# A change to a kernel

A Trainium2 kernel in Tile. Each change is traced through the code before it is run; then its result is given, and at the end why.

## The inputs

From the reference program:

~~~python
D_MODEL = 1024
BATCH = 1
SEQ = 256
DEPTH = 2
HEAD_DIM = 64
A_WIDTH = D_MODEL // 2
A_HEADS = A_WIDTH // HEAD_DIM
DILATED_BRANCHES = ((128, 1), (512, 4), (2048, 16))
BLOCK = 128
B_WIDTH = D_MODEL // 2
B_GROUPS = 4
B_GROUP_CH = B_WIDTH // B_GROUPS
CHUNK = 128
C_WIDTH = D_MODEL // 2
CONV_WIDTH = 31
D_WIDTH = D_MODEL // 2
D_HEADS = D_WIDTH // HEAD_DIM
N_BUCKETS = 32
MAX_DISTANCE = 2048
N_GROUPS = 4
EXPERTS_PER_GROUP = 4
N_EXPERTS = N_GROUPS * EXPERTS_PER_GROUP
EXPERT_TOP_K = 2
D_EXPERT = D_MODEL // 2
EPS = 1e-6
NEG = -1e30
N_EVEN = (DEPTH + 1) // 2
N_ODD = DEPTH // 2
DEPTH_2 = 1
GRID_W = 64
D_A = D_MODEL
A_BLOCKS = 16
A_BW = D_A // A_BLOCKS
CONV_W = 4
RG_C = 8.0
N_HEADS = 16
D_B = N_HEADS * HEAD_DIM
WIN_R = 8
WIN_C = 16
IN_SPLITS = (D_A, D_A, D_B, D_B, D_B, D_B, D_MODEL, D_MODEL)
IN_COLS = sum(IN_SPLITS)
_drawn_inputs = setup_inputs
def setup_inputs(seed=0):
    out = dict(first_inputs(seed))
    for name, value in second_inputs(seed + 1).items():
        if name != "x":
            out[name + "_2"] = value
    return out
def setup_inputs(seed=0):
    import zlib
    import numpy as np
    out = dict(_drawn_inputs(seed))
    spreads = {}
    factors = {'ev_gmlp_ln_g': 3.842,
     'ev_gmlp_ln_b': 8.0,
     'ev_b_s': 2.827,
     'od_b_dw': 7.937,
     'od_conv_ln_g': 2.678,
     'od_conv_ln_b': 8.0,
     'moe_b_group': 8.0,
     'moe_b_router': 8.0,
     'g_pre_2': 3.391,
     'b_r_f_2': 50.764,
     'b_i_f_2': 29.635,
     'b_r_b_2': 59.419,
     'b_i_b_2': 29.833,
     'rpb_2': 8.0,
     'g_final_2': 8.53,
     'conv_b_2': 4.234}
    for name, (base, spread) in spreads.items():
        noise = np.random.default_rng([zlib.crc32(name.encode()), seed]).standard_normal(out[name].shape)
        drawn = base * np.exp(spread * noise) if base else spread * noise
        out[name] = __import__('jax').numpy.asarray(drawn.astype(out[name].dtype))
    for name, factor in factors.items():
        out[name] = (out[name] * factor).astype(out[name].dtype)
    return out
~~~

## The kernel

This version passes the check below. Parts that the changes do not touch are left out, as marked.

~~~python
import math
from contextlib import ExitStack
import numpy as np
import concourse.bass as bass
import concourse.tile as tile
from concourse import mybir
from concourse._compat import with_exitstack
F32 = mybir.dt.float32
F32R = mybir.dt.float32r
BF = mybir.dt.bfloat16
I32 = mybir.dt.int32
AF = mybir.ActivationFunctionType
OP = mybir.AluOpType
AX = mybir.AxisListType
PSUM = bass.MemoryType.PSUM
P = 128
D = 1024
NT = 256
KD = D // P
EPS = 1e-6
NEG = -1e30
RING = 10
RING2 = 4
def _t5_bucket(dist):
    d = np.maximum(dist, 1).astype(np.float32)
    large = 16 + (np.log(d / 16) / np.log(2048 / 16) * 16).astype(np.int32)
    return np.where(dist < 16, dist, np.minimum(large, 31)).astype(np.int32)
def _ada(w):
    n = w.shape[1] // 256
    return w.reshape(KD, P, n, 256).transpose(2, 1, 0, 3)
def _ws(w):
    k, n = w.shape[0] // P, w.shape[1] // 256
    return w.reshape(k, P, n, 2, P).transpose(2, 1, 3, 0, 4)
def _ts(w):
    n = w.shape[1] // 512
    return w.reshape(2, 4, P, n, 512).transpose(3, 0, 2, 1, 4).reshape(2 * n, P, 4, 512)
def _col(v):
    return v.reshape(-1, P).T
COLS = {}
# ... lines 40 to 47 left out
NCOLS = _at
def _layout(i):
    A = {}
# ... lines 51 to 108 left out
def model(ctx: ExitStack, tc: tile.TileContext, A, out, stop=None):
    nc = tc.nc
    V, S, T, G = nc.vector, nc.scalar, nc.tensor, nc.gpsimd
    cst = ctx.enter_context(tc.tile_pool(name="cst", bufs=1))
    ringp = ctx.enter_context(tc.tile_pool(name="ring", bufs=RING2))
    ps = ctx.enter_context(tc.tile_pool(name="ps", bufs=2, space=PSUM))
    def bank(tag, name, shape=(P, 512), dt=F32):
        return ps.tile(list(shape), dt, name=name, tag=tag)
    plan, tiles = [], {}
    state = {"loaded": 0, "taken": 0, "freed": 0, "small": 0, "rings": ([], [])}
    def flat(ap):
        return ap.rearrange("p a b -> p (a b)") if len(ap.shape) == 3 else (
            ap.rearrange("p a b c -> p (a b c)") if len(ap.shape) == 4 else ap)
    def load():
        while state["loaded"] < len(plan):
            j = state["loaded"]
            small = j >= state["small"] or j % RING < RING2
            mine, n = state["rings"][small], RING2 if small else RING - RING2
            if len(mine) >= n and mine[-n] >= state["freed"]:
                break
            mine.append(j)
            w = (ringp if small else ringb).tile([P, 2048], F32, name="ring", tag="ring")
            nc.sync.dma_start(w, flat(plan[j]))
            tiles[j] = w
            state["loaded"] += 1
    def take():
        w = tiles.pop(state["taken"])
        state["taken"] += 1
        return w
    def free(n=1):
        state["freed"] += n
        load()
    def moe_plan(l):
        return [A[f"moe{l}"][e, t] for e in range(16) for t in range(6)]
    def some(n, a, b):
        return [A[n][t] for t in range(a, b)]
    plan += some("ada0", 0, 8) + some("ev_q", 0, 2) + some("ev_v", 0, 2) + some("ev_q", 2, 6) + some("ev_v", 2, 4)
    plan += some("ada0", 8, 24) + some("ev_o", 0, 4) + moe_plan(0)
    plan += some("ada1", 0, 8) + some("od_q", 0, 8) + some("od_v", 0, 2)
    plan += some("ada1", 8, 24) + some("od_o", 0, 4) + moe_plan(1)
    state["small"] = len(plan)
    plan += some("ada2", 0, 8) + some("b2_x", 0, 12) + some("b2_z", 0, 8) + some("b2_v", 0, 4)
    plan += some("b2_z", 8, 16) + some("ada2", 8, 12) + some("b2_z", 16, 24) + some("b2_o", 0, 4)
    cols = cst.tile([P, NCOLS], F32, name="cols")
    nc.sync.dma_start(cols, A["cols"])
    def col(n, k=None):
        a, w = COLS[n]
        return cols[:, a:a + w] if k is None else cols[:, a + k:a + k + 1]
    x = cst.tile([P, 2, D], F32, name="x")
    for t in range(2):
        nc.sync.dma_start(x[:, t], A["x"][t * P:(t + 1) * P])
    jp = cst.tile([P, P], F32, name="jp")
    G.iota(jp, pattern=[[1, P]], base=0, channel_multiplier=-1, allow_small_or_imprecise_dtypes=True)
    ident = cst.tile([P, P], F32, name="ident")
    V.tensor_scalar(ident, jp, 0.0, None, op0=OP.is_equal)
    eps = cst.tile([P, 1], F32, name="eps")
    V.memset(eps, EPS)
    ssq = cst.tile([P, 2, 2], F32, name="ssq")
    sel = cst.tile([P, P], F32, name="sel")
    V.memset(sel, 0.0)
    for j in range(4):
        V.memset(sel[32 * j:32 * j + 1, :], 1.0)
    identr = cst.tile([P, P], F32R, name="identr")
    V.tensor_copy(identr, ident)
    identb = cst.tile([P, P], BF, name="identb")
    V.tensor_copy(identb, ident)
    tri = cst.tile([P, P], BF, name="tri")
    V.tensor_scalar(tri, jp, 0.0, None, op0=OP.is_gt)
    onesb = cst.tile([P, P], BF, name="onesb")
    V.memset(onesb, 1.0)
    iota64 = cst.tile([P, 64], F32, name="iota64")
    G.iota(iota64, pattern=[[1, 64]], base=1, channel_multiplier=0, allow_small_or_imprecise_dtypes=True)
    slot = cst.tile([P, 1], F32, name="slot")
    for h in range(2):
        G.iota(slot[64 * h:64 * h + 64], pattern=[[0, 1]], base=1, channel_multiplier=1, allow_small_or_imprecise_dtypes=True)
    w4 = cst.tile([P, 4], F32, name="w4")
    G.iota(w4, pattern=[[-1, 4]], base=4, channel_multiplier=0, allow_small_or_imprecise_dtypes=True)
    par = cst.tile([P, 2, 4], F32, name="par")
    V.memset(par, 0.0)
    for i in range(2):
        V.memset(par[0:64, i, 2 * i:2 * i + 1], 1.0)
        V.memset(par[64:128, i, 2 * i + 1:2 * i + 2], 1.0)
    rbias = cst.tile([P, 2, 20], F32, name="rbias")
    sc_ = cst.tile([P, 16], F32, name="silu_c")
    S.activation(sc_, cols[:, 0:16], AF.Tanh, scale=0.5)
    V.scalar_tensor_tensor(sc_, sc_, 1.0, cols[:, 0:16], op0=OP.add, op1=OP.mult)
    V.tensor_scalar(sc_, sc_, 0.5, None, op0=OP.mult)
    def bcast(dst, src):
        n = dst.shape[0]
        G.dma_start(dst, bass.AP(tensor=src.tensor, offset=src.offset, ap=[[0, n], [1, src.shape[-1]]]))
    wk = ctx.enter_context(tc.tile_pool(name="wk", bufs=2))
    adap = ctx.enter_context(tc.tile_pool(name="ada", bufs=2))
    big = ExitStack()
    ctx.enter_context(big)
    ringb = big.enter_context(tc.tile_pool(name="ringb", bufs=RING - RING2))
    load()
    def ada_tile(ci, dst):
        w = take().rearrange("p (k n) -> p k n", k=KD)
        p = bank("A", "ada")
        for k in range(KD):
            j = k % 4
            T.matmul(p[32 * j:32 * j + 32, :256], sc_[:, 8 * ci + k:8 * ci + k + 1].to_broadcast([P, 32]),
                     w[:, k], start=k < 4, stop=k >= 4)
        S.activation(dst, p[:, :256], AF.Copy)
        free()
    def ada_cols(ci, n, dst):
        for t in range(n // 2):
            e = adap.tile([P, 512], F32, name="e", tag="e")
            ada_tile(ci, e[:, :256])
            for c in range(2):
                T.matmul(dst[:, 2 * t + c:2 * t + c + 1], e[:, c * P:c * P + P], sel[:, 0:1], start=True, stop=True)
    def ada_ab(ci, bsh, bsc, g, a, b):
        p = bank("B", "adac")
        ada_cols(ci, 8, p[:, 0:8])
        V.tensor_tensor(b, p[:, 0:8], col(bsh), op=OP.add)
        p = bank("B", "adac")
        ada_cols(ci, 8, p[:, 0:8])
        V.tensor_tensor(a, p[:, 0:8], col(bsc), op=OP.add)
        V.scalar_tensor_tensor(a, a, 1.0, col(g), op0=OP.add, op1=OP.mult)
    def ada_row(ci, row):
        for h in range(2):
            e = adap.tile([P, 512], F32, name="e", tag="e")
            ada_tile(ci, e[:, :256])
            ada_tile(ci, e[:, 256:])
            p = bank("B", "adar")
            T.matmul(p, sel, e, start=True, stop=True)
            V.tensor_tensor(row[:, h * 512:h * 512 + 512], p, row[:, h * 512:h * 512 + 512], op=OP.add)
    def ada_dup(ci, row):
        p = bank("B", "adar")
        for h in range(2):
            e = adap.tile([P, 512], F32, name="e", tag="e")
            ada_tile(ci, e[:, :256])
            ada_tile(ci, e[:, 256:])
            T.matmul(p[64 * h:64 * h + 64], sel[:, :64], e, start=True, stop=True)
        V.tensor_tensor(row, p, row, op=OP.add)
    mod = {}
    for n in ("a1_0", "b1_0", "a2_0", "b2_0", "a1_1", "b1_1", "a2_1", "b2_1", "a_2", "b_2"):
        mod[n] = cst.tile([P, 8], F32, name=n)
    g1row = cst.tile([P, D], F32, name="g1row")
    g2dup = cst.tile([P, 512], F32, name="g2dup")
    pools = {}
    def split(w):
        h = pools["hl"].tile([P, 1024], F32R, name="wh", tag="wh")
        l = pools["hl"].tile([P, 1024], F32R, name="wl", tag="wl")
        S.activation(h, w, AF.Copy)
        V.tensor_tensor(l, w, h.bitcast(F32), op=OP.subtract)
        return h, l
    def proj_ws(xh, xl, evac, yh=None, yl=None):
        w = take()
        for c in range(2):
            if c and yh is not None:
                xh, xl = yh, yl
            h, l = split(w[:, c * 1024:c * 1024 + 1024])
            p = bank("A", "pw")[:, :256]
            for k in range(KD):
                hk, lk = h[:, k * P:k * P + P], l[:, k * P:k * P + P]
                T.matmul(p, hk, xh[:, k], start=k == 0, stop=False)
                T.matmul(p, hk, xl[:, k], start=False, stop=False)
                T.matmul(p, lk, xh[:, k], start=False, stop=k == KD - 1)
            evac(c, p)
        free()
    def proj_ts(xh, xl, evac):
        p = [bank("A", "pt0"), bank("A", "pt1")]
        for kk in range(2):
            w = take()
            for q in range(2):
                h, l = split(w[:, q * 1024:q * 1024 + 1024])
                for c in range(2):
                    k = 4 * kk + 2 * q + c
                    hk, lk = h[:, c * 512:c * 512 + 512], l[:, c * 512:c * 512 + 512]
                    for t in range(2):
                        ts = slice(t * P, t * P + P)
                        T.matmul(p[t], xh[:, k, ts], hk, start=k == 0, stop=False)
                        T.matmul(p[t], xl[:, k, ts], hk, start=False, stop=False)
                        T.matmul(p[t], xh[:, k, ts], lk, start=False, stop=k == KD - 1)
            free()
        for t in range(2):
            evac(t, p[t])
    def rsqrt(dst, src, scale):
        n = list(src.shape)[1:]
        v = wk.tile([P] + n, F32, name="rv")
        i = wk.tile([P] + n, I32, name="ri")
        t = wk.tile([P] + n, F32, name="rt")
        V.tensor_scalar(v, src, scale, EPS, op0=OP.mult, op1=OP.add)
        V.tensor_scalar(i, v.bitcast(I32), 1, None, op0=OP.arith_shift_right)
        V.tensor_scalar(dst.bitcast(I32), i, -1.0, 1597463007.0, op0=OP.mult, op1=OP.add)
        for _ in range(3):
            V.tensor_tensor(t, dst, dst, op=OP.mult)
            V.scalar_tensor_tensor(t, t, -0.5, v, op0=OP.mult, op1=OP.mult)
            V.scalar_tensor_tensor(dst, t, 1.5, dst, op0=OP.add, op1=OP.mult)
    def square(t, hh):
        j = wk.tile([P, 512], F32, name="junk", tag="junk", bufs=1)
        S.activation(j, x[:, t, hh * 512:hh * 512 + 512], AF.Square, accum_out=ssq[:, t, hh:hh + 1])
    def norm_scale():
        ss = wk.tile([P, 2], F32, name="ss")
        rs = wk.tile([P, 2], F32, name="rs")
        V.tensor_tensor(ss, ssq[:, :, 0], ssq[:, :, 1], op=OP.add)
        rsqrt(rs, ss, 1.0 / D)
        return rs
    def norm(t_out):
        rs = norm_scale()
        for t in range(2):
            V.tensor_scalar(t_out[:, t], x[:, t], rs[:, t:t + 1], None, op0=OP.mult)
    def to_hT(tn, a, b, xh, xl):
        for k2 in range(4):
            p = bank("B", "tr")
            for c in range(2):
                for t in range(2):
                    k = 2 * k2 + c
                    T.transpose(p[:, c * 256 + t * P:c * 256 + t * P + P], tn[:, t, k * P:k * P + P], ident)
            for c in range(2):
                k = 2 * k2 + c
                f = wk.tile([P, NT], F32, name="hf")
                V.tensor_scalar(f, p[:, c * 256:c * 256 + 256], a[:, k:k + 1], b[:, k:k + 1], op0=OP.mult, op1=OP.add)
                S.activation(xh[:, k], f, AF.Copy)
                V.tensor_tensor(xl[:, k], f, xh[:, k].bitcast(F32), op=OP.subtract)
    def out_proj(oh, ol):
        for hh in range(2):
            def ev(t, p, hh=hh):
                tmp = wk.tile([P, 512], F32, name="t1")
                cs = slice(hh * 512, hh * 512 + 512)
                V.tensor_tensor(tmp, p, g1row[:, cs], op=OP.mult)
                V.tensor_tensor(x[:, t, cs], x[:, t, cs], tmp, op=OP.add)
                square(t, hh)
            proj_ts(oh, ol, ev)
    bcast(rbias.rearrange("p a b -> p (a b)"), A["rows"][0, 0:40])
    def moe_consts(l):
        a2, b2 = mod[f"a2_{l}"], mod[f"b2_{l}"]
        wr = cst.tile([P, KD, 20], F32, name="wr", tag="wr")
        lb = cst.tile([P, 20], F32, name="lb", tag="lb")
        G.dma_start(wr, A[f"rt{l}"])
        p = bank("A", "rbias")[:, :20]
        for k in range(KD):
            T.matmul(p, b2[:, k:k + 1].to_broadcast([P, P]), wr[:, k], start=k == 0, stop=k == KD - 1)
        V.tensor_tensor(lb, p, rbias[:, l], op=OP.add)
        V.tensor_tensor(wr, wr, a2[:, :, None].to_broadcast([P, KD, 20]), op=OP.mult)
        return wr, lb
    def moe(l, wr, lb):
        a2, b2 = mod[f"a2_{l}"], mod[f"b2_{l}"]
        with tc.tile_pool(name=f"moe{l}", bufs=1) as mp, tc.tile_pool(name=f"moew{l}", bufs=2) as mw:
            sm = lambda shape, n, dt=F32: mp.tile([P] + shape, dt, name=n)
            th = mp.tile([P, 2, D], F32R, name="th")
            tl = mp.tile([P, 2, D], F32R, name="tl")
            xT = mp.tile([P, KD, NT], F32, name="xT")
            for k2 in range(4):
                p = bank("B", "tr")
                for c in range(2):
                    for t in range(2):
                        k = 2 * k2 + c
                        T.transpose(p[:, c * 256 + t * P:c * 256 + t * P + P], x[:, t, k * P:k * P + P], ident)
                dst = xT[:, 2 * k2:2 * k2 + 2].rearrange("p a b -> p (a b)")
                if k2 % 2:
                    S.activation(dst, p, AF.Copy)
                else:
                    V.tensor_copy(dst, p)
            rs = norm_scale()
            lg = sm([2, 20], "lg")
            for t in range(2):
                pl = bank("A", "logits")[:, :20]
                for k in range(KD):
                    T.matmul(pl, xT[:, k, t * P:t * P + P], wr[:, k], start=k == 0, stop=k == KD - 1)
                V.scalar_tensor_tensor(lg[:, t], pl, rs[:, t:t + 1], lb, op0=OP.mult, op1=OP.add)
            w4b = w4[:, None, :].to_broadcast([P, 2, 4])
            def top(vals, n):
                m = sm([2], "m" + n)
                o = sm([2, 4], "o" + n)
                w = sm([2], "w" + n)
                V.tensor_reduce(m, vals, axis=AX.X, op=OP.max)
                V.tensor_tensor(o, vals, m[:, :, None].to_broadcast([P, 2, 4]), op=OP.is_equal)
                V.tensor_tensor(o, o, w4b, op=OP.mult)
                V.tensor_reduce(w, o, axis=AX.X, op=OP.max)
                V.tensor_tensor(o, o, w[:, :, None].to_broadcast([P, 2, 4]), op=OP.is_equal)
                return m, o
            gm, og = top(lg[:, :, 0:4], "g")
            le = sm([2, 4, 4], "le")
            for t in range(2):
                V.tensor_tensor(le[:, t], lg[:, t, 4:].rearrange("p (g e) -> p g e", g=4),
                                og[:, t, :, None].to_broadcast([P, 4, 4]), op=OP.mult)
            el = sm([2, 4], "el")
            V.tensor_reduce(el, le.rearrange("p t g e -> p t e g"), axis=AX.X, op=OP.add)
            m1, o1 = top(el, "1")
            e2 = sm([2, 4], "e2")
            V.scalar_tensor_tensor(e2, o1, -3e38, el, op0=OP.mult, op1=OP.add)
            mm2, o2 = top(e2, "2")
            se = sm([2, 4], "se")
            V.tensor_tensor(se, o1, o2, op=OP.add)
            Mb = sm([2, 16], "Mb", BF)
            for t in range(2):
                V.tensor_tensor(Mb[:, t].rearrange("p (g e) -> p g e", g=4), og[:, t, :, None].to_broadcast([P, 4, 4]),
                                se[:, t, None, :].to_broadcast([P, 4, 4]), op=OP.mult)
            pr = bank("A", "rank")[:, :48].rearrange("p (t n) -> p t n", t=3)
            T.matmul(pr[:, 0], tri, Mb[:, 0], start=True, stop=True)
            T.matmul(pr[:, 1], onesb, Mb[:, 0], start=True, stop=False)
            T.matmul(pr[:, 1], tri, Mb[:, 1], start=False, stop=True)
            T.matmul(pr[:, 2], onesb, Mb[:, 0], start=True, stop=False)
            T.matmul(pr[:, 2], onesb, Mb[:, 1], start=False, stop=True)
            r = sm([2, 16], "r")
            rb = sm([2, 16], "rb", BF)
            V.scalar_tensor_tensor(r, pr[:, 0:2], 1.0, Mb, op0=OP.add, op1=OP.mult)
            xb = sm([16], "xb")
# ... lines 409 to 423 left out
            V.tensor_tensor(ew[:, 1], mm2, m1, op=OP.subtract)
            S.activation(ew[:, 1], ew[:, 1], AF.Exp)
            V.tensor_scalar(ew[:, 0], ew[:, 1], 1.0, None, op0=OP.add)
            V.reciprocal(ew[:, 0], ew[:, 0])
            V.tensor_tensor(ew[:, 0], ew[:, 0], gw, op=OP.mult)
            V.tensor_tensor(ew[:, 1], ew[:, 1], ew[:, 0], op=OP.mult)
            ge = sm([2, 4], "ge")
            gates = sm([2, 16], "gates")
            for t in range(2):
                V.tensor_scalar(ge[:, t], o1[:, t], ew[:, 0, t:t + 1], None, op0=OP.mult)
                V.scalar_tensor_tensor(ge[:, t], o2[:, t], ew[:, 1, t:t + 1], ge[:, t], op0=OP.mult, op1=OP.add)
                V.tensor_tensor(gates[:, t].rearrange("p (g e) -> p g e", g=4), og[:, t, :, None].to_broadcast([P, 4, 4]),
                                ge[:, t, None, :].to_broadcast([P, 4, 4]), op=OP.mult)
            V.tensor_copy(rb, r)
            z = [[bank("C", "z"), bank("C", "z")], [bank("D", "z"), bank("D", "z")]]
            gc = sm([8], "gc")
            def gather(g, dst):
                oh = mw.tile([P, 2, 4, 64], F32R, name="oh")
                for t in range(2):
                    V.tensor_tensor(oh[:, t], iota64[:, None, :].to_broadcast([P, 4, 64]),
                                    r[:, t, 4 * g:4 * g + 4, None].to_broadcast([P, 4, 64]), op=OP.is_equal)
                for k2 in range(4):
                    p = bank("A", "gat")
                    for c in range(2):
                        k = 2 * k2 + c
                        ks = slice(k * P, k * P + P)
                        n = 0
                        for t in range(2):
                            for src in (th, tl):
                                T.matmul(p[:, c * 256:c * 256 + 256], src[:, t, ks], oh[:, t], start=n == 0, stop=n == 3)
                                n += 1
                    for c in range(2):
                        k = 2 * k2 + c
                        if c:
                            S.activation(dst[:, k], p[:, c * 256:c * 256 + 256], AF.Identity, scale=a2[:, k:k + 1], bias=b2[:, k:k + 1])
                        else:
                            V.tensor_scalar(dst[:, k], p[:, c * 256:c * 256 + 256], a2[:, k:k + 1], b2[:, k:k + 1], op0=OP.mult, op1=OP.add)
                pg = bank("B", "pg")[:, :8].rearrange("p (i e) -> p i e", i=2)
                for i in range(2):
                    for t in range(2):
                        T.matmul(pg[:, i], oh[:, t, 2 * i:2 * i + 2].bitcast(F32), gates[:, t, 4 * g:4 * g + 4], start=t == 0, stop=t == 1)
                gs = mw.tile([P, 2, 4], F32, name="gs")
                V.tensor_tensor(gs, pg, par, op=OP.mult)
                V.tensor_reduce(gc[:, 2 * g:2 * g + 2], gs, axis=AX.X, op=OP.add)
            def oht_of(e, off):
                p = bank("B", "oht")[:, :256]
                for t in range(2):
                    T.matmul(p[:, t * P:t * P + P], rb[:, t, e:e + 1].to_broadcast([P, P]), identb, start=True, stop=True)
                o = mw.tile([P, NT], F32R, name="oht")
                V.tensor_scalar(o, p, off, None, op0=OP.is_equal)
                return o
            def hidden(e, w, xg, gate, ht, done=None):
                u0 = 64 * (e % 2)
                us, gs_ = slice(u0, u0 + 64), slice(64 - u0, 128 - u0)
                for hh in range(2):
                    p = bank("A", "gu")[:, :256]
                    wg = w[2 * hh].rearrange("p (k n) -> p k n", k=KD)
                    wu = w[2 * hh + 1].rearrange("p (k n) -> p k n", k=KD)
                    for k in range(KD):
                        T.matmul(p[gs_], xg[:, k], wg[:, k], start=k == 0, stop=k == KD - 1)
                        T.matmul(p[us], xg[:, k], wu[:, k], start=k == 0, stop=k == KD - 1)
                    if done:
                        done(2)
                    hs = mw.tile([P, 256], F32, name="hs")
                    hd = mw.tile([P, 256], F32, name="hd")
                    S.activation(hs[us], p[gs_], AF.Silu)
                    V.scalar_tensor_tensor(hd[us], hs[us], gate, p[us], op0=OP.mult, op1=OP.mult)
                    pt = bank("B", "hidT")[:, :128].rearrange("p (c s) -> p c s", c=2)
                    for c in range(2):
                        T.transpose(pt[:, c], hd[us, c * P:c * P + P], ident[us, us])
                    V.tensor_copy(ht[:, 2 * hh:2 * hh + 2], pt)
            def down(w, ht):
                y = bank("B", "y")
                for kk in range(2):
                    wd = w[4 + kk].rearrange("p (c h n) -> p c h n", c=2, h=2)
                    for c in range(2):
                        k = 2 * kk + c
                        for h in range(2):
                            T.matmul(y[64 * h:64 * h + 64], ht[:, k], wd[:, c, h], start=k == 0, stop=k == 3)
                yf = mw.tile([P, 512], F32, name="yf")
                yh = mw.tile([P, 512], F32R, name="yh")
                yl = mw.tile([P, 512], F32R, name="yl")
                V.tensor_tensor(yf, y, g2dup, op=OP.mult)
                S.activation(yh, yf, AF.Copy)
                V.tensor_tensor(yl, yf, yh.bitcast(F32), op=OP.subtract)
                return yh, yl
            def scatter(o, yh, yl, first):
                for t in range(2):
                    for src in (yh, yl):
                        for h in range(2):
                            hs = slice(64 * h, 64 * h + 64)
                            T.matmul(z[t][h], o[hs, t * P:t * P + P], src[hs], start=first and src is yh,
                                     stop=src is yl, skip_group_check=True)
            def more_hidden(e, w, b, ht):
                us = slice(64 * (e % 2), 64 * (e % 2) + 64)
                oe = mp.tile([P, 2, 2, 64], F32R, name="oe")
                re = mp.tile([P, 2], F32, name="re")
                V.tensor_scalar(re, r[:, :, e], -64.0 * b, None, op0=OP.add)
                for t in range(2):
                    V.tensor_tensor(oe[:, t], iota64[:, None, :].to_broadcast([P, 2, 64]),
                                    re[:, t:t + 1, None].to_broadcast([P, 2, 64]), op=OP.is_equal)
                pe = bank("A", "gat")
                for k in range(KD):
                    ks = slice(k * P, k * P + P)
                    n = 0
                    for t in range(2):
                        for src in (th, tl):
                            T.matmul(pe[:, k * 64:k * 64 + 64], src[:, t, ks], oe[:, t, 0], start=n == 0, stop=n == 3)
                            n += 1
                xe = mp.tile([P, KD, 64], F32, name="xe")
                for k in range(KD):
                    V.tensor_scalar(xe[:, k], pe[:, k * 64:k * 64 + 64], a2[:, k:k + 1], b2[:, k:k + 1], op0=OP.mult, op1=OP.add)
                pq = bank("B", "pq")[:, :1]
                for t in range(2):
                    T.matmul(pq, oe[:, t].bitcast(F32), gates[:, t, e:e + 1], start=t == 0, stop=t == 1)
                ge1 = mp.tile([P, 1], F32, name="ge1")
                V.tensor_copy(ge1, pq)
                hidden(e, w, xe, ge1[us], ht)
            def more_down(e, w, b, ht):
                y = down(w, ht)
                off = mp.tile([P, 1], F32, name="off")
                V.tensor_scalar(off, slot, 64.0 * b, None, op0=OP.add)
                scatter(oht_of(e, off), *y, False)
            def more(nv, f):
                with tc.If(nv > 0):
                    f(1)
                    with tc.If(nv > 1):
                        f(2)
                        with tc.If(nv > 2):
                            f(3)
            hx = [mp.tile([P, 4, 64], F32, name=f"hx{b}") for b in range(3)]
            later = None
            for e in range(16):
                if e % 4 == 0:
                    xg = mw.tile([P, KD, 256], F32, name="xg")
                    gather(e // 4, xg)
                w = [take() for _ in range(6)]
                i = e % 4
                u0 = 64 * (e % 2)
                nv = nc.values_load(xi[0:1, e:e + 1], min_val=0, max_val=3)
                more(nv, lambda b: more_hidden(e, w, b, hx[b - 1]))
                ht = mw.tile([P, 4, 64], F32, name="ht")
                hidden(e, w, xg[:, :, 64 * i:64 * i + 64], gc[u0:u0 + 64, e // 2:e // 2 + 1], ht, done=free)
                y = down(w, ht)
                scatter(oht_of(e, slot), *y, e == 0)
                more(nv, lambda b: more_down(e, w, b, hx[b - 1]))
                free(2)
            for h in range(2):
                for t in range(2):
                    cs = slice(h * 512, h * 512 + 512)
                    V.tensor_tensor(x[:, t, cs], z[t][h], x[:, t, cs], op=OP.add)
                    square(t, h)
    with tc.tile_pool(name="hl0", bufs=3) as pools["hl"], tc.tile_pool(name="act0", bufs=1) as pools["act"], \
            tc.tile_pool(name="a0", bufs=1) as a0:
        bcast(g1row, A["drows"][0])
        relb = a0.tile([P, 8, 256], F32, name="relb")
        G.dma_start(relb, A["relb"])
        wst = a0.tile([P, 4, P], F32, name="wst")
        G.dma_start(wst, A["wst"])
        rows = a0.tile([P, 1536], F32, name="rows")
        bcast(rows, A["rows"][0, 40:])
        dl = wk.tile([P, 256], F32, name="dl", tag="sb")
        G.iota(dl, pattern=[[-1, 256]], base=128, channel_multiplier=1, allow_small_or_imprecise_dtypes=True)
        cnt = wk.tile([P, 256], F32, name="cntb", tag="pb")
        V.tensor_scalar(cnt, dl, 128.0, None, op0=OP.is_le)
        for st in (4, 16):
            mi = wk.tile([P, 256], I32, name="mi", tag="t1")
            V.tensor_copy(mi, dl)
            V.tensor_scalar(mi, mi, st - 1, None, op0=OP.bitwise_and)
            mf = wk.tile([P, 256], F32, name="mf", tag="hf")
            V.tensor_copy(mf, mi)
            V.scalar_tensor_tensor(cnt, mf, 0.0, cnt, op0=OP.is_equal, op1=OP.add)
        ge = wk.tile([P, 256], F32, name="ge", tag="hf")
        V.tensor_scalar(ge, dl, 0.0, None, op0=OP.is_ge)
        V.tensor_tensor(cnt, cnt, ge, op=OP.mult)
        V.tensor_scalar(ge, cnt, 0.0, NEG, op0=OP.is_equal, op1=OP.mult)
        lc = wk.tile([P, 256], F32, name="lc", tag="sg")
        V.tensor_scalar(lc, cnt, 2.0, math.log(2.0), op0=OP.is_equal, op1=OP.mult)
        V.tensor_tensor(ge, ge, lc, op=OP.add)
        V.tensor_scalar(lc, cnt, 3.0, math.log(3.0), op0=OP.is_equal, op1=OP.mult)
        V.tensor_tensor(cnt, ge, lc, op=OP.add)
        V.tensor_tensor(relb, relb, cnt[:, None, :].to_broadcast([P, 8, 256]), op=OP.add)
        wsm = a0.tile([P, 4, P], F32, name="wsm")
        G.affine_select(wsm, wst, pattern=[[0, 4], [1, P]], compare_op=OP.is_ge, fill=0.0, base=0, channel_multiplier=-1)
        for t in range(2):
            for h in range(2):
                square(t, h)
        ada_ab(0, "bsh1_0", "bsc1_0", "n1_0", mod["a1_0"], mod["b1_0"])
        tn = a0.tile([P, 2, D], F32, name="tn")
        norm(tn)
        xh = pools["act"].tile([P, KD, NT], F32R, name="xh", tag="xh")
        xl = pools["act"].tile([P, KD, NT], F32R, name="xl", tag="xl")
        to_hT(tn, mod["a1_0"], mod["b1_0"], xh, xl)
        qT = a0.tile([P, 4, NT], F32, name="qT")
        kT = a0.tile([P, 4, NT], F32, name="kT")
        uT = a0.tile([P, 4, NT], F32, name="uT")
        vg = a0.tile([P, 2, 2, 512], F32, name="vg", tag="tn")
# ... lines 621 to 625 left out
            def ev(c, p, i=i):
                j = 2 * i + c
                if j < 4:
                    V.tensor_scalar(qT[:, j], p, 0.125, None, op0=OP.mult)
                else:
                    V.tensor_copy(kT[:, j - 4], p)
            proj_ws(xh, xl, ev)
        proj_ts(xh, xl, lambda t, p: V.tensor_copy(v[:, t], p))
        oh = pools["act"].tile([P, KD, NT], F32R, name="xh", tag="xh")
        ol = pools["act"].tile([P, KD, NT], F32R, name="xl", tag="xl")
        st6 = a0.tile([P, 2, 6], F32, name="st6")
        mv = a0.tile([P, 2, 2], F32, name="mv")
        lrs = a0.tile([P, 2], F32, name="lrs")
# ... lines 639 to 642 left out
        for t in range(2):
# ... lines 644 to 649 left out
            t1 = wk.tile([P, 4, P], F32, name="t1")
# ... lines 651 to 654 left out
        for hp in range(4):
            po = bank("D", "po")[:, :256]
            for s in range(2):
# ... lines 658 to 661 left out
                sb = wk.tile([P, 384], F32, name="sb")
                mx = wk.tile([P, 4], F32, name="mx")
# ... lines 664 to 666 left out
                dn = wk.tile([P, 2], F32, name="dn")
# ... lines 668 to 670 left out
                dg = wk.tile([P, 2, P], F32, name="dg")
# ... lines 672 to 677 left out
                pb = wk.tile([P, 384], F32, name="pb")
                S.activation(pb, pt[:, :384], AF.Copy)
                T.matmul(po[r], v[:, 0, h * 64:h * 64 + 64], pb[:, 0:256], start=True, stop=False)
                T.matmul(po[r, 128:256], v[:, 1, h * 64:h * 64 + 64], pb[:, 256:384], start=False, stop=True)
            S.activation(oh[:, hp], po, AF.Copy)
            V.tensor_tensor(ol[:, hp], po, oh[:, hp].bitcast(F32), op=OP.subtract)
# ... lines 684 to 699 left out
    with tc.tile_pool(name="hl1", bufs=3) as pools["hl"], tc.tile_pool(name="act1", bufs=1) as pools["act"], \
            tc.tile_pool(name="a1", bufs=1) as a1:
        bcast(g1row, A["drows"][1])
        negtri = a1.tile([P, P], F32, name="negtri")
        V.tensor_scalar(negtri, jp, 0.0, -1.0, op0=OP.is_le, op1=OP.mult)
        negone = a1.tile([P, P], F32, name="negone")
        V.memset(negone, -1.0)
        meanw = a1.tile([P, P], F32, name="meanw")
        V.memset(meanw, 1.0 / 512)
        msk = a1.tile([P, 2, P], F32R, name="msk")
        for c in range(2):
            V.tensor_scalar(msk[:, c], jp, 0.0, NEG, op0=OP.is_le, op1=OP.mult)
        wdw = a1.tile([P, 124], F32, name="wdw")
        V.tensor_scalar(wdw, col("wdw"), 0.5, None, op0=OP.mult)
        ada_ab(0, "bsh1_1", "bsc1_1", "n1_1", mod["a1_1"], mod["b1_1"])
        tn = a1.tile([P, 2, D], F32, name="tn")
        norm(tn)
        xh = pools["act"].tile([P, KD, NT], F32R, name="xh", tag="xh")
        xl = pools["act"].tile([P, KD, NT], F32R, name="xl", tag="xl")
        to_hT(tn, mod["a1_1"], mod["b1_1"], xh, xl)
        glu = a1.tile([P, 4, 30 + NT], F32, name="glu")
        V.memset(glu[:, :, 0:30], 0.0)
        cv = a1.tile([P, 4, NT], F32, name="cv")
        qT = a1.tile([P, 4, NT], F32, name="qT")
        kT = a1.tile([P, 4, NT], F32, name="kT")
        for i in range(8):
            hold = {}
            def ev(c, p, i=i, hold=hold):
                if i < 4:
                    if c == 0:
                        hold["s"] = wk.tile([P, NT], F32, name="sg")
# ... lines 731 to 740 left out
        v = a1.tile([P, 2, 512], F32, name="v")
        proj_ts(xh, xl, lambda t, p: V.tensor_copy(v[:, t], p))
        def conv(c):
            V.tensor_scalar(cv[:, c], glu[:, c, 0:NT], wdw[:, c * 31:c * 31 + 1], col("bdw", c), op0=OP.mult, op1=OP.add)
            for j in range(1, 31):
                V.scalar_tensor_tensor(cv[:, c], glu[:, c, j:j + NT], wdw[:, c * 31 + j:c * 31 + j + 1], cv[:, c], op0=OP.mult, op1=OP.add)
        oh = pools["act"].tile([P, KD, NT], F32R, name="xh", tag="xh")
        ol = pools["act"].tile([P, KD, NT], F32R, name="xl", tag="xl")
        tc.keep_in_program_order(S.preload_act_table_set("natural_log_exp_and_others"))
        for hp in range(4):
            po = bank("D", "po")[:, :256]
            for s in range(2):
                h, r = 2 * hp + s, slice(64 * s, 64 * s + 64)
                zz = bank("C", "zz")
                T.matmul(zz[:, 0:128], kT[r, hp, 128:256], qT[r, hp, 128:256], start=True, stop=False, skip_group_check=True)
                T.matmul(zz[:, 128:384], kT[r, hp, 0:128], qT[r, hp, 0:256], start=False, stop=False, skip_group_check=True)
                T.matmul(zz[:, 0:256], identr, msk, start=False, stop=True, skip_group_check=True)
                ab = wk.tile([P, 384], F32, name="sb")
                S.activation(ab, zz[:, :384], AF.Abs)
                S.activation(ab, ab, AF.Exp, scale=-1.0)
                S.activation(ab, ab, AF.Ln, bias=1.0)
                V.scalar_tensor_tensor(ab, zz[:, :384], 0.0, ab, op0=OP.max, op1=OP.add)
                T.matmul(zz[:, 0:128], negtri, ab[:, 0:128], start=False, stop=False, skip_group_check=True)
                T.matmul(zz[:, 128:384], negtri, ab[:, 128:384], start=False, stop=False, skip_group_check=True)
                T.matmul(zz[:, 256:384], negone, ab[:, 0:128], start=False, stop=True, skip_group_check=True)
                at = wk.tile([P, 384], F32, name="pb")
                S.activation(at, zz[:, :384], AF.Exp)
                T.matmul(po[r], v[:, 0, h * 64:h * 64 + 64], at[:, 128:384], start=True, stop=False)
                T.matmul(po[r, 128:256], v[:, 1, h * 64:h * 64 + 64], at[:, 0:128], start=False, stop=True)
            S.activation(oh[:, 4 + hp], po, AF.Copy)
            V.tensor_tensor(ol[:, 4 + hp], po, oh[:, 4 + hp].bitcast(F32), op=OP.subtract)
# ... lines 772 to 775 left out
        sq = a1.tile([P, 4, NT], F32, name="sq")
# ... lines 777 to 782 left out
        rs = wk.tile([P, NT], F32, name="sg")
# ... lines 784 to 810 left out
    with tc.tile_pool(name="hl2", bufs=2) as pools["hl"], tc.tile_pool(name="act2", bufs=2) as pools["act"], \
            tc.tile_pool(name="b2", bufs=1) as b2, tc.tile_pool(name="b2w", bufs=2) as bw:
        grow = g1row
        fg = b2.tile([P, D], F32, name="fg", tag="qT")
        bcast(fg, A["drows"][3])
        tn = b2.tile([P, 2, D], F32, name="tn", tag="kT")
# ... lines 817 to 824 left out
        xh = pools["act"].tile([P, KD, NT], F32R, name="xh", tag="xh")
        xl = pools["act"].tile([P, KD, NT], F32R, name="xl", tag="xl")
        to_hT(tn, mod["a_2"], mod["b_2"], xh, xl)
        bcast(grow, A["drows"][2])
        lam = b2.tile([P, 16], F32, name="lam")
        sn = b2.tile([P, 16], F32, name="sn")
        sp_ = b2.tile([P, 16], F32, name="sp_")
        le = b2.tile([P, 16], F32, name="le")
# ... lines 833 to 836 left out
        V.tensor_scalar(sn, le, 2.0, None, op0=OP.add)
        V.reciprocal(sn, sn)
        V.tensor_tensor(le, le, sn, op=OP.mult)
        V.tensor_tensor(sn, le, le, op=OP.mult)
# ... lines 841 to 844 left out
        V.tensor_tensor(sp_, sp_, le, op=OP.mult)
        V.scalar_tensor_tensor(sp_, lam, 0.0, sp_, op0=OP.max, op1=OP.add)
        V.tensor_scalar(sn, sp_, -8.0, None, op0=OP.mult)
        V.tensor_scalar(sp_, sp_, 8.0, None, op0=OP.mult)
        xc = b2.tile([P, KD, NT], F32, name="xc", tag="xc")
        ys = b2.tile([P, KD, NT], F32, name="ys")
        zb = b2.tile([P, KD, NT], F32, name="zb")
        qT = b2.tile([P, KD, NT], F32, name="qT")
        kT = b2.tile([P, KD, NT], F32, name="kT")
        def lru(q):
            R = b2.tile([P, 4, 2, NT], F32, name="lr", tag="lr")
            I = b2.tile([P, 4, 2, NT], F32, name="li", tag="li")
            a = b2.tile([P, 4, 2, NT], F32, name="la", tag="la")
            cs = slice(4 * q, 4 * q + 4)
            for j in range(4):
                c = 4 * q + j
                lw = bw.tile([P, 4, 64], F32, name="lw")
# ... lines 862 to 870 left out
            for j in range(4):
# ... lines 872 to 875 left out
                w = bw.tile([P, 2, NT], F32, name="w")
# ... lines 877 to 886 left out
        for i in range(12):
            def ev(c, p, i=i):
                j = 2 * i + c
                if j < 8:
                    xp = bw.tile([P, NT + 3], F32, name="xp")
# ... lines 892 to 904 left out
        def tanh1(p):
            f = wk.tile([P, NT], F32, name="sg")
            S.activation(f, p, AF.Tanh, scale=0.5)
            return f
        for i in range(4):
            proj_ws(xh, xl, lambda c, p, i=i: V.scalar_tensor_tensor(zb[:, 2 * i + c], tanh1(p), 1.0, p, op0=OP.add, op1=OP.mult))
        yh = pools["act"].tile([P, KD, NT], F32R, name="xh", tag="xh")
        yl = pools["act"].tile([P, KD, NT], F32R, name="xl", tag="xl")
        for i in range(4):
            def ev(c, p, i=i):
                j = 2 * i + c
                f = wk.tile([P, NT], F32, name="hf")
                V.scalar_tensor_tensor(f, tanh1(p), 1.0, p, op0=OP.add, op1=OP.mult)
                V.scalar_tensor_tensor(f, f, 0.5, ys[:, j], op0=OP.mult, op1=OP.mult)
                S.activation(yh[:, j], f, AF.Copy)
                V.tensor_tensor(yl[:, j], f, yh[:, j].bitcast(F32), op=OP.subtract)
            proj_ws(xh, xl, ev)
        v = b2.tile([P, 2, D], F32, name="v", tag="la")
        for hh in range(2):
            proj_ts(xh, xl, lambda t, p, hh=hh: V.tensor_copy(v[:, t, hh * 512:hh * 512 + 512], p))
        mg = b2.tile([P, KD, NT], F32, name="mg", tag="xc")
        for i in range(8):
            hold = {}
            def ev(c, p, i=i, hold=hold):
                if c == 0:
                    hold["s"] = tanh1(p)
                else:
                    V.scalar_tensor_tensor(mg[:, i], hold["s"], 1.0, p, op0=OP.add, op1=OP.mult)
            proj_ws(xh, xl, ev, yh, yl)
        yh = pools["act"].tile([P, KD, NT], F32R, name="xh", tag="xh")
        yl = pools["act"].tile([P, KD, NT], F32R, name="xl", tag="xl")
        for hp in range(8):
            nb = bw.tile([P, 2, 384], F32, name="nb")
            G.dma_start(nb, A["nb"][:, 2 * hp:2 * hp + 2])
            po = bank("D", "po")[:, :256]
            for s in range(2):
                h, r = 2 * hp + s, slice(64 * s, 64 * s + 64)
                sc = bank("C", "sc").rearrange("p (t n) -> p t n", t=2)
                sb = wk.tile([P, 2, 256], F32, name="sb", tag="sb")
                mx = wk.tile([P, 4], F32, name="mx")
                dn = wk.tile([P, 2], F32, name="dn")
# ... lines 946 to 953 left out
                dg = wk.tile([P, 2, P], F32, name="dg")
# ... lines 955 to 960 left out
                pb = wk.tile([P, 2, 256], F32, name="pb", tag="pb")
# ... lines 962 to 964 left out
            f = wk.tile([P, NT], F32, name="hf")
            V.scalar_tensor_tensor(f, po, 0.5, zb[:, hp], op0=OP.mult, op1=OP.mult)
            S.activation(yh[:, hp], f, AF.Copy)
            V.tensor_tensor(yl[:, hp], f, yh[:, hp].bitcast(F32), op=OP.subtract)
        ada_row(1, grow)
        V.tensor_scalar(grow, grow, 0.5, None, op0=OP.mult)
        for i in range(8):
            hold = {}
            def ev(c, p, i=i, hold=hold):
                if c == 0:
                    hold["s"] = tanh1(p)
                else:
                    f = wk.tile([P, NT], F32, name="hf")
                    V.scalar_tensor_tensor(f, hold["s"], 1.0, p, op0=OP.add, op1=OP.mult)
                    V.tensor_tensor(mg[:, i], mg[:, i], f, op=OP.add)
            proj_ws(xh, xl, ev, yh, yl)
        oh = pools["act"].tile([P, KD, NT], F32R, name="xh", tag="xh")
        ol = pools["act"].tile([P, KD, NT], F32R, name="xl", tag="xl")
# ... lines 983 to 986 left out
        fg = b2.tile([P, D], F32, name="fg2", tag="qT")
        bcast(fg, A["drows"][4])
        tn = b2.tile([P, 2, D], F32, name="tnf", tag="kT")
# ... lines 990 to 993 left out
def _build(ins):
    import concourse.bacc as bacc
    nc = bacc.Bacc("TRN2", target_bir_lowering=False, num_devices=1)
    A = {n: nc.dram_tensor(n, a.shape, mybir.dt.from_np(a.dtype), kind="ExternalInput").ap() for n, a in ins.items()}
    out = nc.dram_tensor("out", (NT, D), F32, kind="ExternalOutput").ap()
    with tile.TileContext(nc) as tc:
        model(tc, A, out)
    return nc
def kernel(**inputs):
    from concourse.bass_utils import run_bass_kernel_spmd
    ins = _layout(inputs)
    nc = _build(ins)
    r = run_bass_kernel_spmd(nc, [ins], core_ids=[0])
    return r.results[0]["out"].reshape(1, NT, D)
~~~

## The check

Each version is built for the chip and then run in the instruction-level simulator with its race detector on. The run must end, and the outputs must be finite and agree with the reference within bounds. A version can fail by a data race, a semaphore race, a deadlock, NaN or inf, wrong values, a read of memory that it has not written, or a refusal by the build. The simulator fills memory that was never written with NaN and refuses most reads of bytes that still belong to an earlier tile. Tile gives a tile its slot at its first write; tiles of one tag take their slots in the order in which the code first writes them, while other ready work may be reordered; a deadlock over slots is found when the kernel is built. The race detector takes semaphore waits and drains, with what follows from them, as order. Queue order serves between TensorE's matmuls and transposes, except in the row-tile case below; on another engine it does not order a compute instruction's write after an earlier compute instruction's read, whatever the distance. It also counts as data races, when nothing orders them, two engines on one PSUM bank and 32-partition quadrant, reads included; two matmuls from different row tiles of one tiling mode into one bank and quadrant; and two Pool instructions in which different Q7 cores both read or both write the same 16 partitions, the cores being counted from each operand's start partition. A wait on an engine's compute instruction covers its earlier compute instructions. Most reads of SBUF or PSUM bytes last written under another tensor's name are refused, padding included.

## Change 1, to the kernel above

~~~diff
--- before.py
+++ after.py
@@ -176,6 +176,8 @@
     V.tensor_scalar(tri, jp, 0.0, None, op0=OP.is_gt)
     onesb = cst.tile([P, P], BF, name="onesb")
     V.memset(onesb, 1.0)
+    zerob = cst.tile([P, 512], BF, name="zerob")
+    V.memset(zerob, 0.0)
     iota64 = cst.tile([P, 64], F32, name="iota64")
     G.iota(iota64, pattern=[[1, 64]], base=1, channel_multiplier=0, allow_small_or_imprecise_dtypes=True)
     slot = cst.tile([P, 1], F32, name="slot")
@@ -507,12 +509,15 @@
                 S.activation(yh, yf, AF.Copy)
                 V.tensor_tensor(yl, yf, yh.bitcast(F32), op=OP.subtract)
                 return yh, yl
-            def scatter(o, yh, yl, first):
+            for zz in z:
+                for p in zz:
+                    T.matmul(p, zerob[:, :P], zerob, start=True, stop=True, skip_group_check=True)
+            def scatter(o, yh, yl):
                 for t in range(2):
                     for src in (yh, yl):
                         for h in range(2):
                             hs = slice(64 * h, 64 * h + 64)
-                            T.matmul(z[t][h], o[hs, t * P:t * P + P], src[hs], start=first and src is yh,
+                            T.matmul(z[t][h], o[hs, t * P:t * P + P], src[hs], start=False,
                                      stop=src is yl, skip_group_check=True)
             def more_hidden(e, w, b, ht):
                 us = slice(64 * (e % 2), 64 * (e % 2) + 64)
@@ -543,7 +548,7 @@
                 y = down(w, ht)
                 off = mp.tile([P, 1], F32, name="off")
                 V.tensor_scalar(off, slot, 64.0 * b, None, op0=OP.add)
-                scatter(oht_of(e, off), *y, False)
+                scatter(oht_of(e, off), *y)
             def more(nv, f):
                 with tc.If(nv > 0):
                     f(1)
@@ -564,10 +569,12 @@
                 more(nv, lambda b: more_hidden(e, w, b, hx[b - 1]))
                 ht = mw.tile([P, 4, 64], F32, name="ht")
                 hidden(e, w, xg[:, :, 64 * i:64 * i + 64], gc[u0:u0 + 64, e // 2:e // 2 + 1], ht, done=free)
-                y = down(w, ht)
-                scatter(oht_of(e, slot), *y, e == 0)
+                if e:
+                    scatter(*later)
+                later = (oht_of(e, slot), *down(w, ht))
                 more(nv, lambda b: more_down(e, w, b, hx[b - 1]))
                 free(2)
+            scatter(*later)
             for h in range(2):
                 for t in range(2):
                     cs = slice(h * 512, h * 512 + 512)
~~~

### Trace

1. Hunks in order.
 - Hunk 1 adds `zerob`, [P, 512] BF in pool `cst`, 1,024 bytes per partition, with a memset on VectorE.
 - Hunk 2 adds four matmuls over the banks of `z` (tags C, C, D, D). `scatter` loses its argument `first`, and every scatter matmul now has `start=False`.
 - Hunk 3 drops the `False` from the call in `more_down`.
 - Hunk 4 moves the scatter of expert e to iteration e+1, after `hidden`. Tiles of tags `oht`, `yh`, `yl` (pool `mw`, two buffers) are carried in `later`, and a last `scatter(*later)` follows the loop. `oht_of` now precedes `down`.

2. `zerob`: is it written before it is read, and legal? `V.memset(zerob, 0.0)` covers all 512 columns on all 128 partitions, under that name. The matmul takes lhsT [128, 128] and rhs [128, 512], both BF, so the output is [128, 512] fp32, which is 2,048 bytes and one whole bank. The growth is 1 KiB per partition, and a full total cannot be formed because pool contents are left out.

3. Do the new names collide? `zz` and `p` in the loop are locals of `moe`. `gather`, `oht_of` and `hidden` each assign their own `p`, so no closure reads the loop's value. `z` is assigned before `gather` is defined, ahead of the new loop. The name `z` still reaches `scatter` as a closure.

4. Do the `has_written` bits come out right? The PSUM page of the Trainium skill says that a matmul with `first_mm` clears the bits of its whole bank over the written quadrants and then overwrites and sets them. Each zeroing matmul covers one bank and 128 partitions, so after it every element holds 0 with its bit set. Every later matmul with `start=False` then adds. For e=0, trip t=0, src=yh, h=0: z[0][0] becomes 0 plus the product. Previously that matmul overwrote, so the value is the same. No other matmul with `start=True` targets tags C or D inside the printed part of the loop: `gather` uses A and B, `hidden` A and B, `down` and `oht_of` B, `more_hidden` A and B.

5. Why might the initialisation matter? With nv>0 at e=0, `more_down(0, …)` runs before `scatter(*later)` for e=0. Its matmuls have `start=False` and land on zeros with bits set. The deferred scatter adds afterwards, also with `start=False`. Nothing is wiped, and the sum is only reordered.

6. Is every expert scattered once? At e=0 `if e:` is false and `later` becomes expert 0's tiles. At e=1 expert 0 is scattered, then `later` is expert 1. At e=8 expert 7 goes. At e=15 expert 14 goes, and the call after the loop sends 15. That is 16 scatters, before `V.tensor_tensor(x[:, t, cs], z[t][h], …)` reads the banks. The first `later = None` is never unpacked.

7. Do the zeroing matmuls race with the scatters on PE? The zeroing uses 128 rows. The scatter uses `o[hs]`, 64 rows from partition 0 or 64. Row tile 0 always goes to z[t][0] and row tile 64 to z[t][1], so two row tiles of the 64-row mode never share a bank. The stated fault concerns different row tiles of one tiling mode; the zeroing has the whole array as its tile, another mode, and comes earlier in the PE queue, where matmuls start and complete in program order by the tensor engine page. The readers and writers on other engines are ordered by Tile's tracking.

8. What about the neighbours of the moved scatter? Before it are the `hidden` transposes into tag B with `ident[us, us]`; after it the `oht_of` matmuls into tag B. Those banks differ from C and D. The `V.tensor_copy(ht…, pt)` read is on tag B as well.

9. Slots of `yh`, `yl`, `oht`: can the carried tile block a later one? Without overflow, e=0 takes slot 0 and holds it. At e=1 `scatter` reads it, but `down(1)` can take slot 1 in any case. At e=2, slot 0 is free once expert 0's scatter has finished, which precedes it in the text. At most two are live, so no cycle arises on this path.

10. With overflow the traced code contains all three nested calls. Let expert e hold slot s. `f(1)` takes the other slot, freed by the scatter of e-1, which is already issued. `f(2)` then needs a slot while s stays held until iteration e+1, beyond the `If`. If slots were handed out in strict rotation, `f(2)` would need s, whose reader stands after the block, and that would deadlock. But allocation is from a pool of free slots, not by rotation: the slot of `f(1)` is free after its own scatter, which precedes `f(2)`. `f(3)` reuses it again.

11. Does a release inside the block count for a deeper block? In the version before, main, `f(1)`, `f(2)`, `f(3)` went through the same two buffers. With main already finished, `f(1)` and `f(2)` could fill both, and `f(3)` then needed a release from within the conditional. The new need is one level earlier and of the same kind. What remains is a slim doubt over how slots are chosen.

12. `yf` is consumed inside `down` and is not carried. `off`, `oe`, `re` and `xe` are in `mp` and are unchanged. PSUM tag B: `oht_of` reads its bank with `V.tensor_scalar(o, p, …)` before `y` needs another, so swapping the two calls adds no held bank.

13. Ring tiles: `down(w, ht)` still reads `w[4]` and `w[5]` before `free(2)`, and `more_down` does too. The deferred scatter reads no ring tile, so the loads find the same releases as before. `ht` is last read in `down` or by its own expert, and is not carried.

14. Tags C and D: `z` now gets its first write before the loop rather than at the first scatter. Earlier users of these tags include the attention banks `zz` (layer 1) and `po`, read before `moe` begins. Four banks are requested against two per tag, so they fit. The same holds in layer 1, where the banks are zeroed again; `x` reads of layer 0's `z` must finish before later tiles take the slots.

15. Weighing: no certain fault appears. The riskiest access is the `yh` write in `f(2)` while `later` holds a slot; it is closed by the scatter inside `more_down`, which frees the other slot first. The stale-bit risk is closed by the `start=True` zeroing over each full bank. A pass is forecast, with a deadlock over slots as the main residue.

Verdict before the run: it passes the check (chance of passing: 80 in 100).

### Result

The version deadlocked.

~~~text
DeadlockException: Deadlock detected!
Tile oh_7990 (needed by I-7991, InstTensorTensor from kernel.py::445) is waiting for a slot of tag 'oh' (without tag= or offset=, a tile's tag is its name) of pool 'moew0' (bufs=2); all of that tag's slots are held by oh_3822, oh_5906.
Tile yh_2214 (needed by I-2203, BassTileConditionalBlock from kernel.py::553) is waiting for a slot of tag 'yh' (without tag= or offset=, a tile's tag is its name) of pool 'moew0' (bufs=2); only 1 of that tag's slots is held (by yh_2198), but this control-flow block can't start until as many are free as its body uses.
Tile ring_2296 (needed by I-2297, InstDMACopy from kernel.py::131) is waiting for a slot of tag 'ring' (without tag= or offset=, a tile's tag is its name) of pool 'ring' (bufs=4); all of that tag's slots are held by ring_1391, ring_1403, ring_2171, ring_2173.
Tile ring_2641 (needed by I-2642, InstDMACopy from kernel.py::131) is waiting for a slot of tag 'ring' (without tag= or offset=, a tile's tag is its name) of pool 'ringb' (bufs=6); all of that tag's slots are held by ring_1455, ring_1489, ring_1535, ring_1569, ring_2142, ring_2144.
If the tiles on a line above must be live at the same time, raise bufs= for their tag or give some of them another tag.
  line 1012, in kernel: nc = _build(ins)
  line 1006, in _build: with tile.TileContext(nc) as tc:
~~~

## Trying a fix

The message says that the conditional block I-2203 waits on tag `yh` of `moew0` although only one of its two slots is held, by yh_2198: a block starts only when as many slots are free as its body uses. `more(nv, lambda b: more_down(...))` calls `down` three times, so it needs both. The change's `later = (oht_of(e, slot), *down(w, ht))` holds one until `scatter(*later)`, which stands after that block. The block waits for the scatter, and the scatter for the block; the `oh` and `ring` lines follow from the stall. `yl` and `oht` have the same slip. The overflow tiles need slots apart from the carried ones. One slot each suffices, since each scatter precedes the next write in the text; moving them to `mp` keeps the total space.

~~~diff
--- before.py
+++ after.py
@@ -468,9 +468,9 @@
                 V.tensor_tensor(gs, pg, par, op=OP.mult)
                 V.tensor_reduce(gc[:, 2 * g:2 * g + 2], gs, axis=AX.X, op=OP.add)
-            def oht_of(e, off):
+            def oht_of(e, off, m=""):
                 p = bank("B", "oht")[:, :256]
                 for t in range(2):
                     T.matmul(p[:, t * P:t * P + P], rb[:, t, e:e + 1].to_broadcast([P, P]), identb, start=True, stop=True)
-                o = mw.tile([P, NT], F32R, name="oht")
+                o = mp.tile([P, NT], F32R, name="oht" + m)
                 V.tensor_scalar(o, p, off, None, op0=OP.is_equal)
                 return o
@@ -495,5 +495,5 @@
                         T.transpose(pt[:, c], hd[us, c * P:c * P + P], ident[us, us])
                     V.tensor_copy(ht[:, 2 * hh:2 * hh + 2], pt)
-            def down(w, ht):
+            def down(w, ht, m=""):
                 y = bank("B", "y")
                 for kk in range(2):
@@ -504,6 +504,6 @@
                             T.matmul(y[64 * h:64 * h + 64], ht[:, k], wd[:, c, h], start=k == 0, stop=k == 3)
                 yf = mw.tile([P, 512], F32, name="yf")
-                yh = mw.tile([P, 512], F32R, name="yh")
-                yl = mw.tile([P, 512], F32R, name="yl")
+                yh = mp.tile([P, 512], F32R, name="yh" + m)
+                yl = mp.tile([P, 512], F32R, name="yl" + m)
                 V.tensor_tensor(yf, y, g2dup, op=OP.mult)
                 S.activation(yh, yf, AF.Copy)
@@ -546,8 +546,8 @@
                 hidden(e, w, xe, ge1[us], ht)
             def more_down(e, w, b, ht):
-                y = down(w, ht)
+                y = down(w, ht, "_m")
                 off = mp.tile([P, 1], F32, name="off")
                 V.tensor_scalar(off, slot, 64.0 * b, None, op0=OP.add)
-                scatter(oht_of(e, off), *y)
+                scatter(oht_of(e, off, "_m"), *y)
             def more(nv, f):
                 with tc.If(nv > 0):
~~~

Of the carried kinds, the block now asks only for `oht_m`, `yh_m` and `yl_m`, which nothing outside it holds, and reuses one slot per nested call as `oe` and `xe` already do. The carried tiles have one slot each, freed by `scatter(*later)` before the next `oht_of` and `down`. Ten KiB per partition move from `mw` to `mp`, so only `zerob` adds space. A hidden fault at the zeroing matmuls or a space limit remains possible, but the order looks acyclic. Chance of passing: 87 in 100.

The patched version passed the check.

The run confirms that the carried tiles caused the deadlock, and that `zerob` and the moved tiles fit; the patched version was not run on a chip. The patch cures the fault and keeps the deferred scatter. It gives up the second buffer of each set: a next `yh`, `yl` or `oht` waits for its forerunner's scatter. "so it needs both" is inferred; the message shows only a demand above the one free slot.

## Why change 1 failed

The rule that decides the case is in the message: a control-flow block cannot start until as many slots of a tag are free as its body uses. It applies at entry, to the nested calls together, whatever is released inside the body later.

In the earlier kernel the same blocks stood over the same two buffers. There `scatter(oht_of(e, slot), *y, e == 0)` came before `more(nv, lambda b: more_down(e, w, b, hx[b - 1]))`, so the main tiles' slots could be released before the block had to start.

On a chip. The build stops while the instructions are being ordered, so no program exists and nothing reaches a chip.

The trace in hindsight. Step 10 went wrong. It raised the right question and closed it with "the slot of `f(1)` is free after its own scatter, which precedes `f(2)`", treating slots inside the block as handed out one instruction at a time. Tile schedules an `If` as one unit, so its demand must be met at entry, while `later` holds a slot. The printed code showed `bufs=2`, three nested calls of `more_down`, and a holder whose last read stands after the block. The exact count that the body uses is printed nowhere. It is not simply the number of calls: in the patched version three nested calls pass with one slot of each `_m` tag.

Step 11 was also false where it called the new need "one level earlier and of the same kind". In the earlier kernel the main scatter preceded the block; here it follows, so the main slot is never free at entry. Step 9's finding holds only for the path it names, and the block is built whatever `nv` is at run time. Step 15 then cited "the scatter inside `more_down`" as closing the risk, which it does not. The patched version leaves that scatter where it was and passes because the carried tiles no longer share a tag with the block's.

To carry over. When a change carries a tile past a `tc.If` block, count that tile's slot against the block's whole demand for the same tag at entry, because the block cannot start until those slots are free together.
